# A change to a kernel

A Trainium2 kernel in raw Bass. Each change is traced through the code before it is run; then its result is given, and at the end why.

## The inputs

From the reference program:

~~~python
D_MODEL = 1024
BATCH = 1
SEQ = 512
DEPTH = 1
DILATED_GROUPS = ((128, 1), (512, 4), (2048, 16))
N_ATT_GROUPS = 3
ATT_HEADS_PER_GROUP = 4
ATT_HEAD_DIM = 128
ATT_WIDTH = N_ATT_GROUPS * ATT_HEADS_PER_GROUP * ATT_HEAD_DIM
ATT_OUT_WIDTH = ATT_HEADS_PER_GROUP * ATT_HEAD_DIM
ATT_Q_BLOCK = 128
ROPE_THETA = 500000.0
ROPE_DIMS = ATT_HEAD_DIM // 4
MLSTM_HEADS = 4
MLSTM_WIDTH = D_MODEL
MLSTM_HEAD_DIM = MLSTM_WIDTH // MLSTM_HEADS
MLSTM_CHUNK = 64
CONV_WIDTH = 4
D_FF = ((8 * D_MODEL // 3 + 127) // 128) * 128
RMS_EPS = 1e-6
COL_SIZES = (ATT_WIDTH, ATT_WIDTH, ATT_WIDTH, 2 * MLSTM_WIDTH, MLSTM_WIDTH, MLSTM_WIDTH,
             MLSTM_HEADS, MLSTM_HEADS, D_MODEL, D_MODEL)
IN_WIDTH = 3 * ATT_WIDTH + 4 * MLSTM_WIDTH + 2 * MLSTM_HEADS + 2 * D_MODEL
DEPTH_2 = 2
N_MIXERS = 2
N_HEADS = 16
HEAD_DIM = 64
N_KV_HEADS = 4
GROUP = N_HEADS // N_KV_HEADS
IDX_HEADS = 8
IDX_DIM = 64
TOPK_MAX = 256
Q_BLOCK = 128
ROPE_THETA_2 = 10000.0
CONV_WIDTH_2 = 3
def setup_inputs(seed=0):
    out = dict(first_inputs(seed))
    for name, value in second_inputs(seed + 1).items():
        if name != "x":
            out[name + "_2"] = value
    return out
def setup_inputs(seed=0):
    import zlib
    import numpy as np
    out = dict(_drawn_inputs(seed))
    spreads = {}
    factors = {'conv_b': 8.0,
     'mlstm_i_bias': 64.0,
     'ffn2_post_g': 3.201,
     'norm1_g_2': 6.359,
     'norm2_g_2': 8.0,
     'attn_q_norm_g_2': 8.0,
     'attn_k_norm_g_2': 8.0,
     'idx_k_ln_g_2': 8.0,
     'idx_k_ln_b_2': 8.0}
    for name, (base, spread) in spreads.items():
        noise = np.random.default_rng([zlib.crc32(name.encode()), seed]).standard_normal(out[name].shape)
        drawn = base * np.exp(spread * noise) if base else spread * noise
        out[name] = __import__('jax').numpy.asarray(drawn.astype(out[name].dtype))
    for name, factor in factors.items():
        out[name] = (out[name] * factor).astype(out[name].dtype)
    return out
~~~

## The kernel

This version passes the check below. Parts that the changes do not touch are left out, as marked.

~~~python
from contextlib import ExitStack
import numpy as np
import concourse.bass as bass
from concourse import mybir
F32 = mybir.dt.float32
F32R = mybir.dt.float32r
I32 = mybir.dt.int32
ALU = mybir.AluOpType
ACT = mybir.ActivationFunctionType
AX = mybir.AxisListType
P = 128
T = 512
D = 1024
DK = D // P
FF = 2816
FK = FF // P
EPS = 1e-6
NEG = -3.0e38
MASKED = -1.0e30
NRAW = 4
NSPL = 3
INV_2PI = 0.15915494309189535
PI_A = 6.28125
PI_B = 1.9350051879882812e-03
PI_C = 3.0199157663446332e-07
PI = 3.141592653589793
ROUND = 12582912.0
SIN_MAX = 3.1415925
C_ID, C_ONE, C_EPS, C_INVF, C_LOW, C_TRI, C_B64, C_R1, C_R2, C_SEL = (
    0, 128, 256, 257, 260, 388, 516, 644, 676, 804)
C_N = 1316
# ... lines 32 to 61 left out
    def __init__(self, aps):
        self.aps, self.free, self.n = list(aps), [None] * len(aps), 0
    def take(self):
        i = self.n % len(self.aps)
        self.n += 1
        return i, self.aps[i], self.free[i]
class Queues:
    def __init__(self, sems):
        self.sems = sems
        self.ops = {e: [] for e in ("pe", "act", "dve", "pool", "sp")}
        self.count = {s: 0 for s in sems}
        self.seen = {e: {} for e in self.ops}
    def put(self, eng, fn, a, k, w, sem, step):
        q, seen = self.ops[eng], self.seen[eng]
        for t in w:
            if t is not None and seen.get(t[0], 0) < t[1]:
                seen[t[0]] = t[1]
                q.append(("wait", self.sems[t[0]], t[1]))
        if sem is None:
            q.append(("op", fn, a, k, None, 0))
            return None
        self.count[sem] += step
        q.append(("op", fn, a, k, self.sems[sem], step))
        return (sem, self.count[sem])
    def now(self):
        return [(s, self.count[s]) for s in ("pe", "act", "dve", "pool")]
    def run(self, eng, e):
        for op in self.ops[eng]:
            if op[0] == "wait":
                e.wait_ge(op[1], op[2])
            else:
                ins = op[1](*op[2], **op[3])
                if op[4] is not None:
                    ins.then_inc(op[4], op[5])
class Split:
    def __init__(self, hi, lo):
        self.hi, self.lo, self.tok, self.hi_tok = hi, lo, {}, {}
def program(nc, q, mem, A, out, cst, cs_tab, fm_tab, plan):
    chunks = []
    V, S, G, PE, SP = nc.vector, nc.scalar, nc.gpsimd, nc.tensor, nc.sync
    def dve(fn, *a, w=(), **k):
        return q.put("dve", fn, a, k, w, "dve", 1)
    def act(fn, *a, w=(), **k):
        return q.put("act", fn, a, k, w, "act", 1)
    def pool(fn, *a, w=(), **k):
        return q.put("pool", fn, a, k, w, "pool", 1)
    def mm(o, l, r, start, stop, w=(), done=False):
        return q.put("pe", PE.matmul, (o, l, r), dict(start=start, stop=stop), w, "pe" if done else None, 1)
    def tr(o, i, ident, w=(), done=False):
        return q.put("pe", PE.transpose, (o, i, ident), {}, w, "pe" if done else None, 1)
    def load(o, i, sem, w=(), eng="sp"):
        fn = SP.dma_start if eng == "sp" else G.dma_start
        return q.put(eng, fn, (o, i), {}, w, sem, 16)
    C = mem["C"]
    ident, ones = C[:, C_ID:C_ID + P], C[:, C_ONE:C_ONE + P]
    eps = C[:, C_EPS:C_EPS + 1]
    X, HH, HL, F16 = mem["X"], mem["HH"], mem["HL"], mem["F16"]
    TS = mem["TS"]
    PS = mem["PS"]
    VT, MOD, SM = mem["VT"], mem["MOD"], mem["SM"]
    bfree = [None] * 8
    def bank(b):
        return PS[:, b, :]
    st = dict(use=0, dma=0, spl=0, hold=False, pool=False)
    raw_tok, spl_tok, pe_done = {}, {}, {}
    RAW, WH, WL = mem["RAW"], mem["WH"], mem["WL"]
    def issue_dma(j):
        pieces, nk = plan[j]
        r = j % NRAW
        for c0, ap in pieces:
            n = ap.shape[1]
            tok = load(RAW[:, r, 0:nk, c0:c0 + n], ap.rearrange("(k p) n -> p k n", p=P), f"raw{r}",
                       w=[spl_tok.get(j - NRAW)])
        raw_tok[j] = tok
    def issue_split(j):
        pieces, nk = plan[j]
        r, s = j % NRAW, j % NSPL
        wd = max(c0 + ap.shape[1] for c0, ap in pieces)
        prev = pe_done.get(j - NSPL)
        t = act(S.activation, WH[:, s, 0:nk, 0:wd], RAW[:, r, 0:nk, 0:wd], ACT.Copy, w=[raw_tok[j], prev])
        e, fn = (pool, G.tensor_tensor) if st["pool"] else (dve, V.tensor_tensor)
        spl_tok[j] = e(fn, WL[:, s, 0:nk, 0:wd], RAW[:, r, 0:nk, 0:wd],
                         WH[:, s, 0:nk, 0:wd].bitcast(F32), ALU.subtract, w=[t, raw_tok[j], prev])
    def advance(i):
        while True:
            j = st["dma"]
            if j < len(plan) and j <= i + NRAW and (j < NRAW or j - NRAW in spl_tok):
                issue_dma(j)
                st["dma"] += 1
                continue
            j = st["spl"]
            if not st["hold"] and j < st["dma"] and j < i + NSPL and (j < NSPL or j - NSPL in pe_done):
                issue_split(j)
                st["spl"] += 1
                continue
            break
    def use(pieces, nk):
        i = st["use"]
        st["use"] += 1
        chunks.append((pieces, nk))
        if plan is None:
            return i, WH[:, 0], WL[:, 0], None
        advance(i)
        s = i % NSPL
        return i, WH[:, s], WL[:, s], spl_tok[i]
    def wslice(w, r0, nk, c0, n):
        return [(0, w[r0:r0 + nk * P, c0:c0 + n])]
    background = []
    def pump():
        for g in list(background):
            try:
                next(g)
            except StopIteration:
                background.remove(g)
    def drain():
        while background:
            pump()
    busy = [False] * 8
    def grab(pool_):
        while True:
            for b in pool_:
                if not busy[b]:
                    busy[b] = True
                    pool_.remove(b)
                    pool_.append(b)
                    return b
            yield
    def release(b, t):
        bfree[b] = t
        busy[b] = False
    def fm(pieces, nk, x, kt0, b, first=True, last=True, n=P):
# ... lines 193 to 206 left out
        return t
    def fm_head(chs, x, each=None, after=None):
        used = [use(pieces, DK) for pieces, _ in chs]
        for k in range(DK):
# ... lines 211 to 224 left out
        for _ in chs:
# ... lines 226 to 229 left out
    def tm(pieces, x, b, n, c0=0):
        i, wh, wl, wt = use(pieces, DK)
        for tb in range(4):
            o = PS[:, b, tb * n:(tb + 1) * n]
            ts = slice(tb * P, (tb + 1) * P)
            for k in range(DK):
                w = [wt, x.tok[k]] + ([bfree[b]] if tb == 0 and k == 0 else [])
                mm(o, x.hi[:, k, ts], wh[:, k, c0:c0 + n], k == 0, False, w=w)
                mm(o, x.lo[:, k, ts], wh[:, k, c0:c0 + n], False, False)
                t = mm(o, x.hi[:, k, ts], wl[:, k, c0:c0 + n], False, k == DK - 1, done=tb == 3 and k == DK - 1)
        pe_done[i] = t
        return t
    XR, VS = mem["XR"], mem["VS"]
    def rows(ap):
        if len(ap.shape) == 2:
            return ap.rearrange("a (r c) -> (a r) c", c=P)
        return ap.rearrange("a j (r c) -> (a j r) c", c=P)
# ... lines 247 to 274 left out
    IB, FB = mem["IB"], mem["FB"]
    load(IB[:, :], A["mlstm_i_bias"].rearrange("a h -> h a"), "ib", eng="pool")
    t_ib = load(FB[:, :], A["mlstm_f_bias"].rearrange("a h -> h a"), "ib", eng="pool")
    t_c2 = load(C[:, C_LOW:C_N], cst[:, C_LOW:C_N], "c2", eng="pool")
    def vec(name, k=0):
        c = col[name] + k
        return VT[:, c:c + 1]
# ... lines 282 to 285 left out
    CA, ADA, ASUM = mem["CA"], mem["ADA"], mem["ASUM"]
    ada = dict(n=0, sum=None, read=None, ca=None, mod=None)
    ada_in, ada_done = {}, {}
    def ada_load(m):
        if m < 192:
            c, k = (m // 8) % 12, m % 8
            ada_in[m] = load(ADA[:, m % 2, :], A["ada_w_2"][m // 96][k * P:(k + 1) * P, c * 512:(c + 1) * 512],
                             f"ada{m % 2}", w=[ada_done.get(m - 2)])
    def ada_step():
# ... lines 295 to 307 left out
        if m < 192:
# ... lines 309 to 312 left out
            else:
                src = ADA[:, m % 2, :]
                t = pool(G.tensor_scalar, src, src, CA[:, k:k + 1], None, ALU.mult, w=w)
                t = pool(G.tensor_tensor, ASUM[:, :], ASUM[:, :], src, ALU.add, w=[t])
            ada["sum"] = ada_done[m] = t
            ada_load(m + 2)
        ada["n"] += 1
    for m in range(2):
        ada_load(m)
    sq = Ring([TS[:, 4, :], TS[:, 5, :]])
    nt = Ring([TS[:, i, :] for i in range(4)])
    acc, diag, RC = TS[:, 6, :], TS[:, 7, :], mem["RC"]
    ss = dict(tok=None, n=0, free=None, pre=None, rc=None)
    x_tok = [None] * DK
    RB, CB = 4, 5
    def sqrt_table():
        ss["pre"] = act(S.activation, RC[:, 4:5], eps, ACT.Sqrt, w=[t_c, ss["pre"]])
    def sumsq(src, w, eng="dve"):
        if ss["n"] == 0:
            t0 = act(S.activation, acc, src, ACT.Square, w=list(w) + [ss["free"]])
            ss["tok"] = t0
            sqrt_table()
        else:
            i, ap, fr = sq.take()
            t0 = act(S.activation, ap, src, ACT.Square, w=list(w) + [fr])
            if ss["n"] == DK - 1:
                ss["last"] = i, ap, t0
            else:
                e, fn = (pool, G.tensor_tensor) if eng == "pool" else (dve, V.tensor_tensor)
                ss["tok"] = sq.free[i] = e(fn, acc, acc, ap, ALU.add, w=[t0, ss["tok"]])
        ss["n"] += 1
        return t0
    def column_sums(src, first, last, w):
        for tb in range(4):
            t = q.put("pe", PE.matmul, (PS[:, CB, tb:tb + 1], src[:, tb * P:(tb + 1) * P], ones[:, 0:1]),
                      dict(start=first and tb == 0, stop=last, skip_group_check=True),
                      list(w) + ([bfree[CB]] if first else []), "pe" if tb == 3 else None, 1)
        return t
    def rstd_rows():
        i, ap, t = ss["last"]
        column_sums(acc, True, False, [ss["tok"], t_c])
        t = column_sums(ap, False, True, [t])
        ss["free"], ss["n"] = t, 0
        sq.free[i] = t
        t = act(S.activation, RC[:, 0:4], PS[:, CB, 0:4], ACT.Sqrt, bias=eps, scale=1.0 / D, w=[t, ss["rc"]])
        bfree[CB] = t
        t = dve(V.reciprocal, RC[:, 0:4], RC[:, 0:4], w=[t])
        w = [t] + q.now()
        for tb in range(4):
            t = dve(V.tensor_scalar, diag[:, tb * P:(tb + 1) * P], ident, RC[:, tb:tb + 1], None, ALU.mult, w=w)
        ss["rc"] = t
        if plan is not None and st["use"] < len(plan):
            advance(st["use"])
        return t
    def rstd_bank(t):
        return mm(bank(RB), ones, diag, True, True, w=[t, bfree[RB]], done=True)
    def finish_rstd():
        return rstd_bank(rstd_rows())
    H = Split(HH, HL)
    def normed(t_r, gain, shift=None, t_g=None):
        def each(k):
            i, ap, fr = nt.take()
            t = dve(V.scalar_tensor_tensor, ap, X[:, k, :], gain(k), bank(RB), ALU.mult, ALU.mult, w=[t_r, t_g, x_tok[k], fr])
            bfree[RB] = t
            if shift is None:
                t2 = act(S.activation, HH[:, k, :], ap, ACT.Copy, w=[t])
            else:
                t2 = act(S.activation, HH[:, k, :], ap, ACT.Identity, bias=shift(k), w=[t])
            H.hi_tok[k] = t2
            hi = HH[:, k, :].bitcast(F32)
            if k % 2:
                if shift is not None:
                    t2 = act(S.activation, ap, ap, ACT.Identity, bias=shift(k), w=[t2])
                t3 = pool(G.tensor_tensor, HL[:, k, :], ap, hi, ALU.subtract, w=[t2, t])
            elif shift is None:
                t3 = dve(V.tensor_tensor, HL[:, k, :], ap, hi, ALU.subtract, w=[t2, t])
            else:
                t3 = dve(V.scalar_tensor_tensor, HL[:, k, :], ap, shift(k), hi, ALU.add, ALU.subtract, w=[t2, t])
            nt.free[i] = t3
            H.tok[k] = t3
        return each
    def scaled(k, src, w, gain):
        t = H.hi_tok[k] = act(S.activation, HH[:, k, :], src, ACT.Copy, scale=gain(k), w=w)
        t = H.tok[k] = dve(V.scalar_tensor_tensor, HL[:, k, :], src, gain(k), HH[:, k, :].bitcast(F32),
                           ALU.mult, ALU.subtract, w=[t] + list(w))
        return t
    def split_to(x, k, src, w, cols=slice(0, T)):
        hi, lo = x.hi[:, k, cols], x.lo[:, k, cols]
        t = act(S.activation, hi, src, ACT.Copy, w=w)
        t = dve(V.tensor_tensor, lo, src, hi.bitcast(F32), ALU.subtract, w=[t] + list(w))
        x.tok[k] = t
        return t
    HG = mem["HG"]
    def turn_vectors(g):
        c0, n = sizes[g]
        t = tr(PS[:, 7, c0:c0 + n], VS[0:n, g, :], C[0:n, C_ID:C_ID + n], w=[t_vs[g], t_c, bfree[7]], done=True)
        bfree[7] = dve(V.tensor_copy, VT[:, c0:c0 + n], PS[:, 7, c0:c0 + n], w=[t])
        return bfree[7]
    def turn_x(k):
        b = 1 + k % 4
        for tb in range(4):
            t = tr(PS[:, b, tb * P:(tb + 1) * P], XR[:, tb, k * P:(k + 1) * P], ident,
                   w=[t_x, t_c, bfree[b]], done=tb == 3)
        x_tok[k] = t
    t_v = turn_vectors(0)
    ada["ca"] = act(S.activation, CA[:, :], VT[:, col["c_2"]:col["c_2"] + 8], ACT.Silu, w=[t_v])
    for k in range(4):
        turn_x(k)
    if plan is not None:
        issue_split(0)
        st["spl"] = 1
    def first_tile(k):
        if k == 4 and plan is not None:
            st["hold"] = False
            advance(0)
        b = 1 + k % 4
        t = scaled(k, bank(b), [x_tok[k], t_v], lambda j: vec("ffn1_pre_g", j))
        t = x_tok[k] = dve(V.tensor_copy, X[:, k, :], bank(b), w=[x_tok[k]])
        bfree[b] = t
    def first_sums(k):
        sumsq(X[:, k, :], [x_tok[k]], "pool")
        if k < 4:
            turn_x(k + 4)
    U = Split(mem["UH"], mem["UL"])
    silu_r = Ring([TS[:, 0, :], TS[:, 1, :]])
    prod_r = Ring([TS[:, 2, :], TS[:, 3, :]])
    RS = TS[:, 8, :]
    def ffn_up(wg, wu, each, after=None, heads=2, scale=False, between=None):
        t = {}
        before = q.now()
        order = [(n, w) for n in range(FK) for w in range(2)]
        def chunk(n, w):
            return wslice((wg, wu)[w], 0, DK, n * P, P), (2 * n) % 4 + w
        for key, tok in zip(order, fm_head([chunk(*o) for o in order[:heads]], H, each, after)):
            t[key] = tok
        if scale:
            tr_ = rstd_rows()
            for n, w in order[heads:4]:
                c, b = chunk(n, w)
                t[n, w] = fm(c, DK, H, 0, b)
            tr_ = rstd_bank(tr_)
            t_rs = bfree[RB] = act(S.activation, RS, bank(RB), ACT.Copy, w=[tr_] + before)
        for i in range(2):
            silu_r.free[i], prod_r.free[i] = nt.free[i], nt.free[2 + i]
        for n in range(FK):
            for w in range(2):
                if (n, w) not in t:
                    c, b = chunk(n, w)
                    t[n, w] = fm(c, DK, H, 0, b)
            bg, bu = (2 * n) % 4, (2 * n) % 4 + 1
            i, s_ap, fr = silu_r.take()
            if scale:
                ts_ = bfree[bg] = dve(V.tensor_tensor, s_ap, bank(bg), RS, ALU.mult, w=[t[n, 0], fr, t_rs] + before)
                ts_ = act(S.activation, s_ap, s_ap, ACT.Silu, w=[ts_])
            else:
                ts_ = bfree[bg] = act(S.activation, s_ap, bank(bg), ACT.Silu, w=[t[n, 0], fr] + before)
            j, p_ap, fr = prod_r.take()
            if scale:
                tp = bfree[bu] = dve(V.tensor_tensor, p_ap, RS, bank(bu), ALU.mult, w=[t[n, 1], fr, t_rs])
                tp = dve(V.tensor_tensor, p_ap, p_ap, s_ap, ALU.mult, w=[ts_, tp])
            else:
                tp = bfree[bu] = dve(V.tensor_tensor, p_ap, s_ap, bank(bu), ALU.mult, w=[ts_, t[n, 1], fr])
            silu_r.free[i] = tp
            prod_r.free[j] = split_to(U, n, p_ap, [tp])
            if between and n == 3:
                between()
        for i in range(2):
            nt.free[i], nt.free[2 + i] = silu_r.free[i], prod_r.free[i]
    def ffn_down(wd, n, b):
        for c, nk in ((0, 8), (8, 8), (16, 6)):
            t = fm(wslice(wd, c * P, nk, n * P, P), nk, U, c, b, first=c == 0, last=c == 16)
        return t
    def keep_f(n, b, t, gain):
        t0 = act(S.activation, F16[:, n, :], bank(b), ACT.Copy, scale=gain(n), w=[t] + gk["hg"])
        bfree[b] = sumsq(bank(b), [t, t0])
    def residual_tile(t_r, k, on_pool):
        i, ap, fr = nt.take()
        t = dve(V.tensor_tensor, ap, F16[:, k, :], bank(RB), ALU.mult, w=[t_r, fr])
        bfree[RB] = t
        e, fn = (pool, G.tensor_tensor) if on_pool else (dve, V.tensor_tensor)
        nt.free[i] = x_tok[k] = e(fn, X[:, k, :], X[:, k, :], ap, ALU.add, w=[t])
    def ffn_first(each, after, heads, wg, wu, wd, post, between=None):
        ffn_up(wg, wu, each, after, heads, True, between)
        for n in range(DK):
            keep_f(n, n % 4, ffn_down(wd, n, n % 4), lambda k: HG[:, post + k:post + k + 1])
    def later_vectors():
        for g in range(1, 4):
            t = turn_vectors(g)
        gk["hg"] = []
        for j, name in enumerate(("ffn1_post_g", "ffn2_post_g")):
            gk["hg"].append(dve(V.tensor_scalar, HG[:, 8 * j:8 * j + 8], VT[:, col[name]:col[name] + 8], 0.5, None,
                                ALU.mult, w=[t]))
    gk = {}
    ffn_first(first_tile, first_sums, 1, A["ffn1_w_gate"][0], A["ffn1_w_up"][0], A["ffn1_w_down"][0], 0, later_vectors)
    t_r = finish_rstd()
    for k in range(DK):
        residual_tile(t_r, k, k % 3 > 0)
        sumsq(X[:, k, :], [x_tok[k]])
    t_r = finish_rstd()
    CS1, FMT = mem["CS1"], mem["FMT"]
    before = q.now()
    t_cs = load(CS1[0:32, :], cs_tab, "cs", w=before, eng="pool")
    t_fm = load(FMT[:, :], fm_tab, "fm", w=before, eng="pool")
    w_in = A["w_in"][0]
    SETS = mem["SETS"]
    set_free = [[], []]
    AT, ML, MG = Split(mem["ATH"], mem["ATL"]), Split(mem["MLH"], mem["MLL"]), Split(mem["MGH"], mem["MGL"])
    lb = Ring([0, 1])
    def lbank():
        return lb.take()[1]
    XB = [5, 6]
    def gates():
        ig, xf, nz, lf, cb = (TS[0:4, i, :] for i in range(5))
        t_ig = dve(V.tensor_scalar, ig, PS[0:4, gk["bi"], :], IB[:, 0:1], None, ALU.add, w=[gk["ti"], t_ib] + before)
        bfree[gk["bi"]] = t_ig
        t = dve(V.tensor_scalar, xf, PS[0:4, gk["bf"], :], FB[:, 0:1], None, ALU.add, w=[gk["tf"], t_ib])
        bfree[gk["bf"]] = t
        t1 = act(S.activation, nz, xf, ACT.Abs, w=[t])
        t1 = act(S.activation, nz, nz, ACT.Exp, scale=-1.0, w=[t1])
        t1 = act(S.activation, nz, nz, ACT.Ln, bias=C[0:4, C_ONE:C_ONE + 1], w=[t1])
        t = dve(V.scalar_tensor_tensor, lf, xf, 0.0, nz, ALU.min, ALU.subtract, w=[t1, t])
        t = dve(V.memset, xf, 1.0, w=[t])
        t = dve(V.tensor_tensor_scan, cb, xf, lf, 0.0, ALU.mult, ALU.add, w=[t])
        t_av = dve(V.tensor_tensor, ig, ig, cb, ALU.subtract, w=[t, t_ig])
        gk["mx"] = dve(V.tensor_tensor_scan, MX, ig, ig, 0.0, ALU.max, ALU.max, w=[t_av])
        t = dve(V.tensor_tensor, EM, cb, MX, ALU.add, w=[gk["mx"]])
        gk["em"] = act(S.activation, EM, EM, ACT.Exp, scale=-1.0, w=[t])
        for _ in range(8):
            yield
        b = yield from grab(XB)
        for sb in range(4):
            t = tr(PS[:, b, sb * 4:sb * 4 + 4], ig[:, sb * P:(sb + 1) * P], C[0:4, C_ID:C_ID + 4],
                   w=[t_av, bfree[b]], done=sb == 3)
        t = dve(V.tensor_copy, AVT[:, :], PS[:, b, 0:16], w=[t])
        release(b, t)
        gk["avt"] = t
    MX, EM = TS[0:4, 7, :], TS[0:4, 8, :]
    AVT = mem["AVT"]
    gk["bi"], gk["bf"] = 7, 2
    gk["ti"], gk["tf"] = fm_head(
        [(wslice(w_in, 0, DK, 8704, P), gk["bi"]), (wslice(w_in, 0, DK, 8708, P), gk["bf"])],
        H, normed(t_r, lambda k: vec("mix_pre_g", k)))
    for e in ("pe", "act", "dve", "pool"):
        q.ops[e].append(("wait", q.sems["c2"], t_c2[1]))
    background.append(gates())
    pump()
    nt.free[0:4] = [None] * 4
    rope_t = Ring([TS[:, 5, :], TS[:, 6, :]])
    def rope_first(dst, t, tok, key):
        x = yield from grab(XB)
        t2 = mm(PS[0:32, x, :], C[0:32, C_R1:C_R1 + 32], dst[0:32, :], True, True, w=[t, bfree[x]], done=True)
        i, ap, fr = rope_t.take()
        t3 = dve(V.tensor_tensor, ap[0:32, :], PS[0:32, x, :], CS1[0:32, T:2 * T], ALU.mult, w=[t2, fr, t_cs] + before)
        release(x, t3)
        t4 = dve(V.tensor_tensor, dst[0:32, :], dst[0:32, :], CS1[0:32, 0:T], ALU.mult, w=[t, t2])
        t4 = dve(V.tensor_tensor, dst[0:32, :], dst[0:32, :], ap[0:32, :], ALU.add, w=[t4, t3])
        rope_t.free[i] = t4
        tok[key] = [t, t4]
    def to_tokens(dst, t, tok, key):
        b = yield from grab(XB)
        for tb in range(4):
            t2 = tr(PS[:, b, tb * P:(tb + 1) * P], dst[:, tb * P:(tb + 1) * P], ident, w=[t, bfree[b]], done=tb == 3)
        t2 = act(S.activation, dst, bank(b), ACT.Copy, w=[t2])
        release(b, t2)
        tok[key] = [t2]
    def att_project(hd, s, tok):
        free = set_free[s]
        for g in range(3):
            for which, base in ((0, 0), (1, 1536), (2, 3072)):
                key = 2 * g + which if which < 2 else 6 + g
                dst = SETS[:, s, key, :]
                b = lbank()
                t = fm(wslice(w_in, 0, DK, base + (4 * g + hd) * P, P), DK, H, 0, b)
                t = act(S.activation, dst, bank(b), ACT.Copy, w=[t] + free)
                bfree[b] = t
                background.append((rope_first if which < 2 else to_tokens)(dst, t, tok, key))
    sm_n = [0]
    def small():
        c = sm_n[0] % 32
        sm_n[0] += 1
        return SM[:, 2 * c:2 * c + 1]
    pt_r = Ring([TS[:, 3, :], TS[:, 4, :]])
    att = dict(s_free=[bfree[2], bfree[3], bfree[4]], p_free=None)
    SCALE = float(P) ** -0.5
    def attention(hd, s, tok):
# ... lines 598 to 600 left out
        for tb in range(4):
            W = (tb + 1) * P
# ... lines 603 to 669 left out
    def mlstm(hd, s, tok):
# ... lines 671 to 727 left out
        for _ in range(3):
# ... lines 729 to 734 left out
        for c in range(2):
            t2 = dve(V.scalar_tensor_tensor, hm[c], hm[c], vec("mlstm_head_g", 2 * hd + c), dn, ALU.mult, ALU.mult, w=[t] + tq)
            t2 = dve(V.tensor_tensor, hm[c], hm[c], SETS[:, s, 6 + c, :], ALU.mult, w=[t2] + tok[6 + c])
            t2 = split_to(ML, 2 * hd + c, hm[c], [t2])
        set_free[s] = [t2, tn[1]]
    tok = None
    for n in range(8):
        todo, tok = tok, {}
        if todo is not None:
            background.append((attention if n <= 4 else mlstm)((n - 1) % 4, (n - 1) % 2, todo))
        (att_project if n < 4 else ml_project)(n % 4, n % 2, tok)
        drain()
    background.append(mlstm(3, 1, tok))
    wa, wm = A["w_att_branch"][0], A["w_mlstm_branch"][0]
    T1 = mem["T1"]
    before = q.now()
    gate_r = Ring([SETS[:, 0, 8, :], CS1[:, 0:T], CS1[:, T:2 * T]])
    t1_tok = []
    def gated_branch(n, gc, w, x, nk, b):
        t = fm(wslice(w_in, 0, DK, gc + n * P, P), DK, H, 0, b)
        i, ap, fr = gate_r.take()
        t = act(S.activation, ap, bank(b), ACT.Sigmoid, w=[t, fr] + before)
        bfree[b] = t
        b2 = lbank()
        t2 = fm(wslice(w, 0, nk, n * P, P), nk, x, 0, b2)
        return i, ap, t, b2, t2
    for n in range(DK):
        i, ap, t, b2, t2 = gated_branch(n, 8712, wa, AT, 4, lbank())
# ... lines 763 to 766 left out
    before = q.now()
    gate_r = Ring([TS[:, i, :] for i in range(4)])
    for n in range(DK):
        i, ap, t, b2, t2 = gated_branch(n, 9736, wm, ML, 8, lbank())
        t = dve(V.tensor_tensor, ap, ap, bank(b2), ALU.mult, w=[t, t2])
        bfree[b2] = t
        t = dve(V.tensor_tensor, ap, ap, T1[:, n, :], ALU.add, w=[t, t1_tok[n]])
        gate_r.free[i] = split_to(MG, n, ap, [t] + before)
    w_out = A["w_out"][0]
    for n in range(DK):
        keep_f(n, n % 4, fm(wslice(w_out, 0, DK, n * P, P), DK, MG, 0, n % 4), lambda k: vec("mix_post_g", k))
    nt.free[0:4] = gate_r.free
    t_r = finish_rstd()
    def second_tile(k):
        residual_tile(t_r, k, False)
        scaled(k, X[:, k, :], [x_tok[k]], lambda j: vec("ffn2_pre_g", j))
    ffn_first(second_tile, lambda k: sumsq(X[:, k, :], [x_tok[k]], "pool"), 2, A["ffn2_w_gate"][0], A["ffn2_w_up"][0], A["ffn2_w_down"][0], 8)
    t_r = finish_rstd()
    for k in range(DK):
        residual_tile(t_r, k, k % 3 > 0)
        sumsq(X[:, k, :], [x_tok[k]])
    def mods(l, j, t):
        o = 96 + 16 * l + 8 * j
        sh, gt = 48 * l + 24 * j, 48 * l + 24 * j + 16
        g0 = col[("norm1_g_2", "norm2_g_2")[j]] + 8 * l
        t = dve(V.scalar_tensor_tensor, MOD[:, o:o + 8], MOD[:, sh + 8:sh + 16], 1.0, VT[:, g0:g0 + 8],
                ALU.add, ALU.mult, w=[t])
        return (t, lambda k: MOD[:, o + k:o + k + 1], lambda k: MOD[:, sh + k:sh + k + 1],
                lambda k: MOD[:, gt + k:gt + k + 1])
    while ada["n"] <= 192:
        ada_step()
    t_mod = ada["mod"]
    t_g, gain, shift, gate = mods(0, 0, t_mod)
    POSI = mem["POSI"]
    t_pos = load(POSI[:, :], A["positions_2"][0:1, :].to_broadcast([P, T]), "pos", w=q.now(), eng="pool")
    t_r = finish_rstd()
    w_att = A["attn_w_in_2"][0]
    head_banks = [lbank(), lbank()]
    head_toks = fm_head(list(zip([[(0, w_att[:, 2048:2112]), (64, w_att[:, 2048:2112])],
                                  wslice(w_att, 0, DK, 1536, P)], head_banks)),
                        H, normed(t_r, gain, shift, t_g))
    QT, KD, VV, QI, KI = mem["QT"], mem["KD"], mem["VV"], mem["QI"], mem["KI"]
    MASK, WI, SCW = mem["MASK"], mem["WI"], mem["SCW"]
    O = Split(mem["OH"], mem["OL"])
    B64 = C[:, C_B64:C_B64 + P]
    before = q.now()
    xr = Ring([TS[:, 0, :], TS[:, 1, :], ADA[:, 0, :], ADA[:, 1, :]])
    s2r = Ring([TS[:, 2, :], TS[:, 7, :], ASUM[:, :]])
    rr = Ring([TS[:, 3, :], TS[:, 4, :]])
    t_ki, t_qi, t_q, t_k, t_vv = {}, {}, {}, {}, {}
    def rope(x_ap, i, t_x_, dst, toks, key):
        b = yield from grab(XB)
        t = mm(bank(b), C[:, C_R2:C_R2 + P], x_ap, True, True, w=[t_x_, bfree[b]], done=True)
        j, ap, fr = rr.take()
        t2 = dve(V.tensor_tensor, ap, bank(b), sinT, ALU.mult, w=[t, fr, t_cs2])
        release(b, t2)
        t3 = pool(G.tensor_tensor, dst, x_ap, cosT, ALU.mult, w=[t, t_x_, t_cs2] + before)
        t3 = dve(V.tensor_tensor, dst, dst, ap, ALU.add, w=[t3, t2])
        rr.free[j] = xr.free[i] = t3
        xr_busy[i] = False
        toks[key] = t3
    xr_busy = [False] * 4
    def take_x():
        while xr_busy[xr.n % 4]:
            pump()
        i, x, fr = xr.take()
        xr_busy[i] = True
        return i, x, fr
    def project(c0, scale=1.0, head=None):
        if head is None:
            b = lbank()
            t = fm(wslice(w_att, 0, DK, c0, P), DK, H, 0, b)
        else:
            b, t = head_banks[head], head_toks[head]
        i, x, fr = take_x()
        t2 = act(S.activation, x, bank(b), ACT.Copy, scale=scale, w=[t, fr] + before)
        bfree[b] = t2
        return i, x, b, t, t2
    def index_key(i, x, t):
        xbk = yield from grab(XB)
        t2 = mm(bank(xbk), B64, x, True, True, w=[t, bfree[xbk]], done=True)
        t = dve(V.scalar_tensor_tensor, x, bank(xbk), -1.0 / 64.0, x, ALU.mult, ALU.add, w=[t2, t])
        release(xbk, t)
        j, s2, fr = s2r.take()
        t2 = act(S.activation, s2, x, ACT.Square, w=[t, fr] + before)
        yield
        xbk = yield from grab(XB)
        t2 = mm(bank(xbk), B64, s2, True, True, w=[t2, bfree[xbk]], done=True)
        t2 = act(S.activation, s2, bank(xbk), ACT.Sqrt, bias=eps, scale=1.0 / 64.0, w=[t2])
        release(xbk, t2)
        t2 = dve(V.reciprocal, s2, s2, w=[t2])
        t = dve(V.tensor_tensor, x, x, s2, ALU.mult, w=[t, t2])
        s2r.free[j] = t
        t = dve(V.tensor_scalar, x, x, vec("idx_k_ln_g_2"), vec("idx_k_ln_b_2"), ALU.mult, ALU.add, w=[t])
        for _ in range(5):
            yield
        yield from rope(x, i, t, KI[:, :], t_ki, 0)
    st["pool"] = True
    i, x, b, _, t_xi = project(2048, head=0)
    first_qi = project(1536, head=1)
    CS2 = mem["CS2"]
    pf, ang, kr, tmp = (mem["CST"][:, i, :] for i in range(4))
    cosT, sinT = CS2[:, 0, :], CS2[:, 1, :]
    t = dve(V.tensor_copy, pf, POSI[:, :], w=[t_pos] + before)
    t_pf = t
# ... lines 872 to 877 left out
    t2 = dve(V.tensor_scalar, ang, ang, PI / 2, None, ALU.add, w=[t1])
    t2 = dve(V.tensor_scalar, tmp, ang, PI, -2.0 * PI, ALU.is_gt, ALU.mult, w=[t2])
    t2 = dve(V.tensor_tensor, ang, ang, tmp, ALU.add, w=[t2])
    t2 = dve(V.tensor_scalar, cosT, ang, SIN_MAX, -SIN_MAX, ALU.min, ALU.max, w=[t2])
    t1 = act(S.activation, sinT, sinT, ACT.Sin, w=[t1, t2])
    t_cs2 = act(S.activation, cosT, cosT, ACT.Sin, w=[t2])
    before = q.now()
    background.append(index_key(i, x, t_xi))
    for c in range(4):
        i, x, b, _, t = project(1536 + c * P) if c else first_qi
        background.append(rope(x, i, t, QI[:, c, :], t_qi, c))
        if c == 1:
            b = lbank()
            t = tm(wslice(w_att, 0, DK, 2112, 8), H, b, 8)
            t_wi = dve(V.tensor_scalar, WI[:, :], PS[:, b, 0:32], float(8 ** -0.5 * 64 ** -0.5), None, ALU.mult, w=[t] + before)
            bfree[b] = t_wi
    t_mask = [None] * 4
    tri = C[:, C_TRI:C_TRI + P]
    rel = Ring([TS[:, 5, :], TS[:, 6, :]])
    sring = Ring([2, 3, 4])
    M8 = mem["M8"]
    GT, EQ = TS[:, 8, :], SCW[:, 2, :]
    def indexer():
        while len(t_qi) < 4 or len(t_ki) < 1:
            yield
        t_mask[0] = dve(V.tensor_scalar, MASK[:, 0, 0:P], tri, MASKED, None, ALU.max, w=before)
        for tb in range(1, 4):
            W = (tb + 1) * P
            ts = slice(tb * P, (tb + 1) * P)
            sc, wk = SCW[:, 0, 0:W], SCW[:, 1, 0:W]
            for h in range(8):
                b = sring.take()[1]
                r = slice(64 * (h % 2), 64 * (h % 2) + 64)
                t = mm(PS[:, b, 0:W], QI[r, h // 2, ts], KI[r, 0:W], True, True, w=[t_qi[h // 2], t_ki[0], bfree[b]], done=True)
                wi = WI[:, tb * 8 + h:tb * 8 + h + 1]
                if h == 0:
                    ta = dve(V.tensor_scalar, sc, PS[:, b, 0:W], 0.0, wi, ALU.max, ALU.mult, w=[t, t_wi] + before)
                    bfree[b] = ta
                else:
                    j, ap, fr = rel.take()
                    t = act(S.activation, ap[:, 0:W], PS[:, b, 0:W], ACT.Relu, w=[t, fr] + before)
                    bfree[b] = t
                    ta = dve(V.scalar_tensor_tensor, sc, ap[:, 0:W], wi, sc, ALU.mult, ALU.add, w=[t, ta])
                    rel.free[j] = ta
                yield
            ta = dve(V.tensor_tensor, sc[:, W - P:W], sc[:, W - P:W], tri, ALU.add, w=[ta])
            src = sc
            for n in range(16):
                ta = dve(V.max, M8[:, :], src, w=[ta])
                if n < 15:
                    ta = dve(V.match_replace, wk, M8[:, :], src, -3.4e38, w=[ta])
                    src = wk
                if n % 2:
                    yield
            cnt, need = small(), small()
            thr = M8[:, 7:8]
            gt, eq, pf_ = GT[:, 0:W], EQ[:, 0:W], wk
            ta = dve(V.tensor_scalar, gt, sc, thr, None, ALU.is_gt, ALU.add, accum_out=cnt, w=[ta] + before)
            tn_ = dve(V.tensor_scalar, need, cnt, -1.0, 128.0, ALU.mult, ALU.add, w=[ta])
            te_ = dve(V.tensor_scalar, eq, sc, thr, None, ALU.is_equal, w=[ta])
            te_ = dve(V.tensor_tensor_scan, pf_, eq, eq, 0.0, ALU.add, ALU.bypass, w=[te_])
            te_ = dve(V.scalar_tensor_tensor, eq, pf_, need, eq, ALU.is_le, ALU.mult, w=[te_, tn_])
            te_ = dve(V.tensor_tensor, gt, gt, eq, ALU.add, w=[te_])
            t_mask[tb] = dve(V.tensor_scalar, MASK[:, tb, 0:W], gt, -1.0, -MASKED, ALU.add, ALU.mult, w=[te_])
            yield
    ix = indexer()
    background.append(ix)
    def q_tile(c, i, x, t, j, s2, t2):
        for tb in range(4):
            o = tb * 16 + 2 * c
            t2 = mm(PS[:, 7, o:o + 2], s2[:, tb * P:(tb + 1) * P], B64[:, 0:P:64], True, True, w=[t2, bfree[7]], done=tb == 3)
        s2r.free[j] = t_rq[0] = t2
        yield from rope(x, i, t, QT[:, c, :], t_q, c)
    def k_tile(c, i, x, t, j, s2, t2):
        xbk = yield from grab(XB)
        t2 = mm(bank(xbk), B64, s2, True, True, w=[t2, bfree[xbk]], done=True)
        t2 = act(S.activation, s2, bank(xbk), ACT.Sqrt, bias=eps, scale=1.0 / 64.0, w=[t2])
        release(xbk, t2)
        t2 = dve(V.reciprocal, s2, s2, w=[t2])
        t = dve(V.tensor_tensor, x, x, s2, ALU.mult, w=[t, t2])
        s2r.free[j] = t
        for _ in range(5):
            yield
        kt, tk = mem["KT"][:, c, :], {}
        yield from rope(x, i, t, kt, tk, 0)
        for j in range(2):
# ... lines 964 to 966 left out
    def v_tile(c, x, i, t):
        b = yield from grab(XB)
        for tb in range(4):
            t2 = tr(PS[:, b, tb * P:(tb + 1) * P], x[:, tb * P:(tb + 1) * P], ident, w=[t, bfree[b]], done=tb == 3)
        t2 = act(S.activation, VV[:, :, c * P:(c + 1) * P], bank(b).rearrange("p (t n) -> p t n", t=4), ACT.Copy, w=[t2] + before)
        release(b, t2)
        xr.free[i] = t2
        xr_busy[i] = False
        t_vv[c] = t2
    t_rq = [None]
    for c in range(2):
        i, x, b, t, t2 = project(1280 + c * P)
        background.append(v_tile(c, x, i, t2))
    for fn, n, c0, gname in ((k_tile, 2, 1024, "attn_k_norm_g_2"), (q_tile, 8, 0, "attn_q_norm_g_2")):
        for c in range(n):
            i, x, b, t, t2 = project(c0 + c * P, vec(gname))
            j, s2, fr = s2r.take()
            t3 = act(S.activation, s2, bank(b), ACT.Square, w=[t, t2, fr] + before)
            bfree[b] = t3
# ... lines 986 to 991 left out
    RQ = mem["RQ"]
    t = act(S.activation, RQ[:, :], PS[:, 7, 0:64], ACT.Sqrt, bias=eps, scale=1.0 / 64.0, w=[t_rq[0]])
    bfree[7] = t
# ... lines 995 to 997 left out
    PT = [F16[:, 4 * i:4 * i + 4, :].rearrange("p s (a b t) -> p s a b t", a=2, b=2) for i in range(2)]
    pt_free = [None, None]
    before = q.now()
    def probs(tb, g, i4):
        h = 4 * g + i4
        W = (tb + 1) * P
# ... lines 1004 to 1012 left out
        bfree[b] = t
# ... lines 1014 to 1019 left out
    def turned(tb, g, i4, j, ap, t):
        b = xb2.take()[1]
        for sb in range(tb + 1):
            t2 = tr(PS[:, b, sb * P:(sb + 1) * P], ap[:, sb * P:(sb + 1) * P], ident, w=[t, bfree[b]], done=sb == tb)
        pr_r.free[j] = t2
        t2 = act(S.activation, PT[g % 2][:, 0:tb + 1, i4 % 2, i4 // 2, :],
                 PS[:, b, 0:(tb + 1) * P].rearrange("p (s t) -> p s t", t=P), ACT.Copy, w=[t2, pt_free[g % 2]] + before)
        bfree[b] = t2
        return t2
    def values(tb, g, t):
        for par in range(2):
            for sb in range(tb + 1):
                t2 = mm(PS[64 * par:64 * par + 64, 7, 0:256], VV[:, sb, g * 64:(g + 1) * 64],
                        PT[g % 2][:, sb, par, :, :].rearrange("p b t -> p (b t)"), sb == 0, sb == tb,
                        w=[t, t_vv[g // 2], bfree[7]], done=par == 1 and sb == tb)
        t = t2
        for i2 in range(2):
            t = split_to(O, 2 * g + i2, PS[:, 7, i2 * P:(i2 + 1) * P], [t2, t], cols=slice(tb * P, (tb + 1) * P))
        bfree[7] = t
        pt_free[g % 2] = t2
# ... lines 1040 to 1042 left out
    AHEAD, LATE = 5, 3
# ... lines 1044 to 1056 left out
    def gated(n, b, t, gate_):
        x_tok[n] = dve(V.scalar_tensor_tensor, X[:, n, :], bank(b), gate_(n), X[:, n, :], ALU.mult, ALU.add, w=[t, x_tok[n]])
        bfree[b] = x_tok[n]
        sumsq(X[:, n, :], [x_tok[n]])
# ... lines 1061 to 1063 left out
    def ffn_second(l):
        t_g, gain, shift, gate = mods(l, 1, t_mod)
        ffn_up(A["ffn_w_gate_2"][l], A["ffn_w_up_2"][l], normed(finish_rstd(), gain, shift, t_g))
        for n in range(DK):
            t = ffn_down(A["ffn_w_down_2"][l], n, n % 4)
            gated(n, n % 4, t, gate)
    ffn_second(0)
    t_g, gain, shift, gate = mods(1, 0, t_mod)
    t_r = finish_rstd()
    CV = Split(mem["CVH"], mem["CVL"])
    wc = A["conv_w_in_2"][0]
    def three(n):
        return [wslice(wc, 0, DK, j * D + n * P, P) for j in (1, 2, 0)]
    head_toks = fm_head(list(zip(three(0)[:2], (0, 1))), H, normed(t_r, gain, shift, t_g))
    head_toks.append(fm(three(0)[2], DK, H, 0, 2))
    before = q.now()
# ... lines 1080 to 1086 left out
        bfree[bs[0]] = t
        t = dve(V.tensor_tensor, z, z, bank(bs[1]), ALU.mult, w=[t, tt[1]])
        bfree[bs[1]] = t
# ... lines 1090 to 1096 left out
        bfree[bs[2]] = t
# ... lines 1098 to 1102 left out
    OUT = mem["OUT"]
    before = q.now()
    for tb in range(4):
        for half in range(2):
            b = (2 * tb + half) % 4
            for j in range(4):
                k = half * 4 + j
                t = tr(PS[:, b, j * P:(j + 1) * P], X[:, k, tb * P:(tb + 1) * P], ident, w=[x_tok[k], bfree[b]], done=j == 3)
            t = dve(V.tensor_copy, OUT[:, tb, half * 512:(half + 1) * 512], bank(b), w=[t] + before)
            bfree[b] = t
# ... lines 1113 to 1115 left out
def build(nc, A, out, cst, cs_tab, fm_tab):
    with ExitStack() as ctx:
        base = 16512
        top = [base]
        def at(name, shape, dt, off):
            return nc.alloc_sbuf_tensor_at(name, shape, dt, offset=off)
        def new(name, shape, dt=F32):
            n = 4
            for s in shape[1:]:
                n *= s
            off = top[0]
            top[0] += (n + 31) // 32 * 32
            return at(name, shape, dt, off)
# ... lines 1129 to 1138 left out
        def over(name, shape, dt, off):
            mem[name] = at(name, shape, dt, uo + off)
# ... lines 1141 to 1143 left out
        over("ATL", [P, 4, T], F32R, 8192)
        over("MLH", [P, 8, T], F32R, 16384)
        over("MLL", [P, 8, T], F32R, 32768)
        over("SETS", [P, 2, 9, T], F32, 49152)
        over("FMT", [P, 3 * T], F32, 16384)
        over("T1", [P, 8, T], F32, 49152)
        over("CS1", [P, 2 * T], F32, 86016)
        over("MGH", [P, 8, T], F32R, 49152)
        over("MGL", [P, 8, T], F32R, 65536)
        over("CST", [P, 4, T], F32, 67712)
        over("QT", [P, 8, T], F32, 0)
        over("KD", [P, 4, T], F32, 16384)
        over("VV", [P, 4, 256], F32, 24576)
        over("QI", [P, 4, T], F32, 28672)
        over("KI", [P, T], F32, 36864)
        over("MASK", [P, 4, T], F32, 38912)
        over("WI", [P, 32], F32, 47104)
        over("RQ", [P, 64], F32, 47232)
        over("OH", [P, 8, T], F32R, 51328)
        over("OL", [P, 8, T], F32R, 67712)
        over("KT", [P, 2, T], F32, 51328)
        over("SCW", [P, 3, T], F32, 55424)
        over("CS2", [P, 2, T], F32, 84096)
        over("POSI", [P, T], I32, 0)
        over("CVH", [P, 8, T], F32R, 0)
        over("CVL", [P, 8, T], F32R, 16384)
        over("OUT", [P, 4, D], F32, 0)
        mem["RAW"] = new("RAW", [P, NRAW, DK, P])
        mem["WH"] = new("WH", [P, NSPL, DK, P], F32R)
        mem["WL"] = new("WL", [P, NSPL, DK, P], F32R)
        mem["C"] = new("C", [P, C_N])
        mem["TS"] = new("TS", [P, 9, T])
        mem["ADA"] = new("ADA", [P, 2, 512])
        mem["ASUM"] = new("ASUM", [P, 512])
        mem["RC"] = new("RC", [P, 8])
        mem["VT"] = new("VT", [P, 304])
# ... lines 1180 to 1187 left out
        mem["PS"] = ctx.enter_context(nc.psum_tensor("PS", [P, 8, 512], F32))
        names = ["pe", "act", "dve", "pool", "c", "c2", "x", "vs0", "vs1", "vs2", "vs3", "ib", "cs", "fm", "pos", "out", "ada0", "ada1"] + [f"raw{i}" for i in range(NRAW)]
        sems = {n: ctx.enter_context(nc.semaphore(f"s_{n}")) for n in names}
        plan = program(nc, Queues(sems), mem, A, out, cst, cs_tab, fm_tab, None)
# ... lines 1192 to 1195 left out
        def _(e):
            q.run("sp", e)
        @block.gpsimd
        def _(e):
            q.run("pool", e)
        @block.scalar
        def _(e):
            q.run("act", e)
        @block.vector
        def _(e):
            q.run("dve", e)
        @block.tensor
        def _(e):
            q.run("pe", e)
_INS = ['x', 'ffn1_pre_g', 'ffn1_w_gate', 'ffn1_w_up', 'ffn1_w_down', 'ffn1_post_g', 'mix_pre_g', 'w_in', 'conv_w',
        'conv_b', 'mlstm_i_bias', 'mlstm_f_bias', 'mlstm_head_g', 'w_att_branch', 'w_mlstm_branch', 'w_out',
        'mix_post_g', 'ffn2_pre_g', 'ffn2_w_gate', 'ffn2_w_up', 'ffn2_w_down', 'ffn2_post_g', 'c_2', 'positions_2',
        'ada_w_2', 'ada_b_2', 'norm1_g_2', 'norm2_g_2', 'attn_w_in_2', 'attn_q_norm_g_2', 'attn_k_norm_g_2',
        'idx_k_ln_g_2', 'idx_k_ln_b_2', 'attn_w_out_2', 'conv_w_in_2', 'conv_w_2', 'conv_w_out_2', 'ffn_w_gate_2',
        'ffn_w_up_2', 'ffn_w_down_2']
def kernel(**inputs):
    import concourse.bacc as _bacc
    from concourse.bass_utils import run_bass_kernel_spmd as _run
    nc = _bacc.Bacc("TRN2", target_bir_lowering=False, num_devices=1)
    arrays, args = {}, {}
    for name in _INS:
        a = np.ascontiguousarray(inputs[name])
        arrays[f"in_{name}"] = a
        args[name] = nc.dram_tensor(f"in_{name}", a.shape, mybir.dt.from_np(a.dtype), kind="ExternalInput").ap()
    cst, cs_tab, fm_tab = constants()
    extra = []
    for name, a in (("const_tab", cst), ("const_rot", cs_tab), ("const_band", fm_tab)):
        arrays[name] = a
        extra.append(nc.dram_tensor(name, a.shape, F32, kind="ExternalInput").ap())
    out = nc.dram_tensor("out_x", (1, T, D), F32, kind="ExternalOutput").ap()
# ... lines 1231 to 1234 left out
~~~

## The check

Each version is built for the chip and then run in the instruction-level simulator with its race detector on. The run must end, and the outputs must be finite and agree with the reference within bounds. A version can fail by a data race, a semaphore race, a deadlock, NaN or inf, wrong values, a read of memory that it has not written, or a refusal by the build. The simulator fills memory that was never written with NaN and refuses most reads of bytes that still belong to an earlier tile.

## Change 1, to the kernel above

~~~diff
--- before.py
+++ after.py
@@ -370,7 +370,8 @@
         return rstd_bank(rstd_rows())
     H = Split(HH, HL)
     def normed(t_r, gain, shift=None, t_g=None):
-        def each(k):
+        begun = {}
+        def begin(k):
             i, ap, fr = nt.take()
             t = dve(V.scalar_tensor_tensor, ap, X[:, k, :], gain(k), bank(RB), ALU.mult, ALU.mult, w=[t_r, t_g, x_tok[k], fr])
             bfree[RB] = t
@@ -379,6 +380,12 @@
             else:
                 t2 = act(S.activation, HH[:, k, :], ap, ACT.Identity, bias=shift(k), w=[t])
             H.hi_tok[k] = t2
+            begun[k] = i, ap, t, t2
+        def each(k):
+            for j in ((0, 1) if k == 0 else (k + 1,)):
+                if j < DK:
+                    begin(j)
+            i, ap, t, t2 = begun[k]
             hi = HH[:, k, :].bitcast(F32)
             if k % 2:
                 if shift is not None:
@@ -425,14 +432,18 @@
         if k == 4 and plan is not None:
             st["hold"] = False
             advance(0)
-        b = 1 + k % 4
-        t = scaled(k, bank(b), [x_tok[k], t_v], lambda j: vec("ffn1_pre_g", j))
-        t = x_tok[k] = dve(V.tensor_copy, X[:, k, :], bank(b), w=[x_tok[k]])
-        bfree[b] = t
+        for j in ((0, 1) if k == 0 else (k + 1,)):
+            if j < DK:
+                b = 1 + j % 4
+                bfree[b] = x_tok[j] = dve(V.tensor_copy, X[:, j, :], bank(b), w=[x_tok[j]])
+        scaled(k, X[:, k, :], [x_tok[k], t_v], lambda j: vec("ffn1_pre_g", j))
     def first_sums(k):
-        sumsq(X[:, k, :], [x_tok[k]], "pool")
+        late_sums(k)
         if k < 4:
             turn_x(k + 4)
+    def late_sums(k):
+        for j in ([k - 1] if k else []) + ([k] if k == DK - 1 else []):
+            sumsq(X[:, j, :], [x_tok[j]], "pool")
     U = Split(mem["UH"], mem["UL"])
     silu_r = Ring([TS[:, 0, :], TS[:, 1, :]])
     prod_r = Ring([TS[:, 2, :], TS[:, 3, :]])
@@ -491,6 +502,12 @@
         bfree[RB] = t
         e, fn = (pool, G.tensor_tensor) if on_pool else (dve, V.tensor_tensor)
         nt.free[i] = x_tok[k] = e(fn, X[:, k, :], X[:, k, :], ap, ALU.add, w=[t])
+    def residual(t_r):
+        for k in range(DK + 2):
+            if k < DK:
+                residual_tile(t_r, k, k % 3 > 0)
+            if k > 1:
+                sumsq(X[:, k - 2, :], [x_tok[k - 2]])
     def ffn_first(each, after, heads, wg, wu, wd, post, between=None):
         ffn_up(wg, wu, each, after, heads, True, between)
         for n in range(DK):
@@ -505,9 +522,7 @@
     gk = {}
     ffn_first(first_tile, first_sums, 1, A["ffn1_w_gate"][0], A["ffn1_w_up"][0], A["ffn1_w_down"][0], 0, later_vectors)
     t_r = finish_rstd()
-    for k in range(DK):
-        residual_tile(t_r, k, k % 3 > 0)
-        sumsq(X[:, k, :], [x_tok[k]])
+    residual(t_r)
     t_r = finish_rstd()
     CS1, FMT = mem["CS1"], mem["FMT"]
     before = q.now()
@@ -527,15 +542,19 @@
         bfree[gk["bi"]] = t_ig
         t = dve(V.tensor_scalar, xf, PS[0:4, gk["bf"], :], FB[:, 0:1], None, ALU.add, w=[gk["tf"], t_ib])
         bfree[gk["bf"]] = t
+        yield
         t1 = act(S.activation, nz, xf, ACT.Abs, w=[t])
         t1 = act(S.activation, nz, nz, ACT.Exp, scale=-1.0, w=[t1])
         t1 = act(S.activation, nz, nz, ACT.Ln, bias=C[0:4, C_ONE:C_ONE + 1], w=[t1])
         t = dve(V.scalar_tensor_tensor, lf, xf, 0.0, nz, ALU.min, ALU.subtract, w=[t1, t])
         t = dve(V.memset, xf, 1.0, w=[t])
+        for _ in range(4):
+            yield
         t = dve(V.tensor_tensor_scan, cb, xf, lf, 0.0, ALU.mult, ALU.add, w=[t])
         t_av = dve(V.tensor_tensor, ig, ig, cb, ALU.subtract, w=[t, t_ig])
         gk["mx"] = dve(V.tensor_tensor_scan, MX, ig, ig, 0.0, ALU.max, ALU.max, w=[t_av])
         t = dve(V.tensor_tensor, EM, cb, MX, ALU.add, w=[gk["mx"]])
+        yield
         gk["em"] = act(S.activation, EM, EM, ACT.Exp, scale=-1.0, w=[t])
         for _ in range(8):
             yield
@@ -778,13 +797,13 @@
     nt.free[0:4] = gate_r.free
     t_r = finish_rstd()
     def second_tile(k):
-        residual_tile(t_r, k, False)
+        for j in ((0, 1) if k == 0 else (k + 1,)):
+            if j < DK:
+                residual_tile(t_r, j, False)
         scaled(k, X[:, k, :], [x_tok[k]], lambda j: vec("ffn2_pre_g", j))
-    ffn_first(second_tile, lambda k: sumsq(X[:, k, :], [x_tok[k]], "pool"), 2, A["ffn2_w_gate"][0], A["ffn2_w_up"][0], A["ffn2_w_down"][0], 8)
+    ffn_first(second_tile, late_sums, 2, A["ffn2_w_gate"][0], A["ffn2_w_up"][0], A["ffn2_w_down"][0], 8)
     t_r = finish_rstd()
-    for k in range(DK):
-        residual_tile(t_r, k, k % 3 > 0)
-        sumsq(X[:, k, :], [x_tok[k]])
+    residual(t_r)
     def mods(l, j, t):
         o = 96 + 16 * l + 8 * j
         sh, gt = 48 * l + 24 * j, 48 * l + 24 * j + 16
@@ -811,7 +830,7 @@
     B64 = C[:, C_B64:C_B64 + P]
     before = q.now()
     xr = Ring([TS[:, 0, :], TS[:, 1, :], ADA[:, 0, :], ADA[:, 1, :]])
-    s2r = Ring([TS[:, 2, :], TS[:, 7, :], ASUM[:, :]])
+    s2r = Ring([TS[:, 2, :], ASUM[:, :]])
     rr = Ring([TS[:, 3, :], TS[:, 4, :]])
     t_ki, t_qi, t_q, t_k, t_vv = {}, {}, {}, {}, {}
     def rope(x_ap, i, t_x_, dst, toks, key):
@@ -896,7 +915,7 @@
     rel = Ring([TS[:, 5, :], TS[:, 6, :]])
     sring = Ring([2, 3, 4])
     M8 = mem["M8"]
-    GT, EQ = TS[:, 8, :], SCW[:, 2, :]
+    GT, EQ = TS[:, 8, :], TS[:, 7, :]
     def indexer():
         while len(t_qi) < 4 or len(t_ki) < 1:
             yield
@@ -927,8 +946,7 @@
                 if n < 15:
                     ta = dve(V.match_replace, wk, M8[:, :], src, -3.4e38, w=[ta])
                     src = wk
-                if n % 2:
-                    yield
+                yield
             cnt, need = small(), small()
             thr = M8[:, 7:8]
             gt, eq, pf_ = GT[:, 0:W], EQ[:, 0:W], wk
@@ -1150,7 +1168,7 @@
         over("CS1", [P, 2 * T], F32, 86016)
         over("MGH", [P, 8, T], F32R, 49152)
         over("MGL", [P, 8, T], F32R, 65536)
-        over("CST", [P, 4, T], F32, 67712)
+        over("CST", [P, 4, T], F32, 67968)
         over("QT", [P, 8, T], F32, 0)
         over("KD", [P, 4, T], F32, 16384)
         over("VV", [P, 4, 256], F32, 24576)
@@ -1159,11 +1177,11 @@
         over("MASK", [P, 4, T], F32, 38912)
         over("WI", [P, 32], F32, 47104)
         over("RQ", [P, 64], F32, 47232)
-        over("OH", [P, 8, T], F32R, 51328)
-        over("OL", [P, 8, T], F32R, 67712)
-        over("KT", [P, 2, T], F32, 51328)
-        over("SCW", [P, 3, T], F32, 55424)
-        over("CS2", [P, 2, T], F32, 84096)
+        over("OH", [P, 8, T], F32R, 51584)
+        over("OL", [P, 8, T], F32R, 67968)
+        over("KT", [P, 2, T], F32, 51584)
+        over("SCW", [P, 2, T], F32, 47488)
+        over("CS2", [P, 2, T], F32, 84352)
         over("POSI", [P, T], I32, 0)
         over("CVH", [P, 8, T], F32R, 0)
         over("CVL", [P, 8, T], F32R, 16384)
~~~

### Trace

1. Hunks in order:
 - `normed`: `begin(k)` split off; `nt` slots TS0-3, bank RB=4, HH.
 - `first_tile`: copy bank→X one tile ahead; `scaled` reads X.
 - `first_sums`/`late_sums`: the sums run one tile late.
 - `residual`: `sumsq` lags by two tiles; used twice.
 - `gates`: extra yields between its TS0-4, TS7, TS8 operations.
 - `second_tile`: `residual_tile` one tile ahead.
 - `s2r`: 3 slots become TS2 and ASUM; EQ moves from SCW[2] to TS7.
 - `indexer`: a yield after each of 16 rounds.
 - Offsets: CST, OH, OL, KT, SCW (2 slots), CS2 move.

2. `normed`. At k=0, `begin(0)` and `begin(1)` run; each k then begins k+1; at k=7, j=8 is skipped. Eight takes in all. Can slot k+1 be taken before its free token exists? With four slots, `begin(4)` runs inside `each(3)` and reuses tile 0's slot, whose `nt.free[i] = t3` was set in `each(0)`. `begin(7)` in `each(6)` reuses tile 3's slot, set in `each(3)`. Closed. The HH write waits only on the DVE token `t`, but that follows `t_r`, built after `w = [t] + q.now()` in `rstd_rows`, so older PE reads of HH are done. For odd k the in-place `act(... ap, ap ... bias=shift(k), w=[t2])` follows the HH activation, and `t3` waits on the new `t2`.

3. `first_tile`. At k=0, X0 and X1 are copied from banks 1 and 2; at k=3, X4 from bank 1; at k=6, X7 from bank 4. Does `x_tok[4]` exist by `first_tile(3)`? `first_sums(0)` calls `turn_x(4)`. Its transposes wait on `bfree[1]`, the copy of tile 0, set in `first_tile(0)`. Likewise `turn_x(7)`, from `first_sums(3)`, uses bank 4, freed by the copy of tile 3 emitted at k=2. The loop of `fm_head` is partly left out; the existing reuse of four banks already needs `after` to follow `each` closely, and one tile of extra lead still leaves three trips.

4. Is a bank released too soon now that `bfree[b]` is the copy only? `scaled` no longer reads the bank; both its operations read X and wait on `x_tok[k]`, which by then is the copy's DVE token. The DVE operation gets `[t] + list(w)`, so its read of freshly written X is guarded. The Trainium skill's VectorE page warns that a same-engine read after write needs a semaphore wait; here one is given. Values are unchanged, being an fp32 copy.

5. `late_sums`: k=0 gives nothing, k=1 gives tile 0, k=4 gives tile 3, k=7 gives tiles 6 and 7. That is eight calls, so `ss["n"] == DK - 1` is met on tile 7 before `rstd_rows`. `residual`: k runs 0 to 9, `sumsq` at k=2 does tile 0, at k=9 tile 7. Also eight. The X tokens are set earlier in each case. The `sq` slots are freed inside `sumsq` itself.

6. `second_tile`: tiles 0 and 1 at k=0, tile 7 at k=6. `residual_tile` sets `nt.free[i]` at once, so running ahead loses no token. `scaled` waits on `x_tok[k]`. `bfree[RB]` ends as tile 7's read, and `rstd_bank` waits on it.

7. `gates`. The first `pump()` now stops after the two bank reads. Are banks 7 and 2 released before `s_free=[bfree[2], ...]` is taken? Both `bfree` lines precede the first yield. Later parts touch TS0-4, 7, 8 while `att_project` runs; its printed writes go to SETS, `rope_t` (TS5, TS6) and banks from `lbank` and XB, so there is no overlap. `nt.free` being reset to None reaches no later `nt` user, since `nt.free[0:4] = gate_r.free` replaces it first.

8. `pt_r` uses TS3 and TS4, which are `lf` and `cb`. Could attention start first? Attention is appended at n=1, after `drain()` at the end of n=0, and `drain` runs until `background` is empty, so the gates' reads are emitted before. The writes in attention are left out; any wait there on a DVE result emitted in attention covers the gates, since the `dve` count then includes them. `gk["em"]` and `gk["avt"]` are also set by that drain, well before `mlstm`. Inside `gates`, `memset` of `xf` follows an operation that waited on `t1`, so the Abs read is over.

9. `s2r` with two slots has no busy flag, unlike `xr`. Is a slot retaken before its generator has stored a token? `index_key` takes slot 0 and frees it after one yield; four QI and two V projections lie before tile K1 needs it. K0 takes slot 1, K1 slot 0, Q0 slot 1. `q_tile` and `k_tile` set `s2r.free[j]` in their first `next`, with no yield before, because `grab` only yields if a bank is busy and every printed user releases within the same step. So one pump between a tile and the second after it suffices. The interior of `fm` and the end of the tile loop are left out, so the pump call is not printed there. The generators' many bare yields and `drain` only at loop ends are written for pumping inside projections; two projections lie in that gap.

10. EQ in TS7. Former holders: `diag`, and slot 1 of the old `s2r`, now removed. `diag`'s PE read is before `before = q.now()`, waited for by the DVE in the indexer. The next `diag` write carries `q.now()`. Printed rings use TS0, 1, 2, 3, 4, 5, 6 and GT has TS8, so TS7 is alone. EQ operands start at partition 0, as GT and `wk` do.

11. More yields: about 25 per `tb` instead of 17. M8 and `wk` belong to the indexer only, and every `max`/`match_replace` carries `ta`. Could attention start before the indexer ends? The emission of `probs` is partly left out. The old SCW (55424) lay under old OH tile 2 (51328+4096), whose ACT write waits only on its `values` inputs, so the kernel needed the indexer finished before then; no printed line counts its yields.

12. Offsets: WI 47104+128=47232; RQ +256=47488; SCW 47488+4096=51584; KT 51584 to 55680; OH 51584 to 67968; OL to 84352; CS2 to 88448, below CS1's end 90112. CST 67968 to 76160 stays clear of SCW, KT and CS2. SCW now lies over MLL's tail and MGH's head, whose PE reads precede `before`. SCW index 2 is used no more in printed lines.

13. Weighing: no fault was followed to a failure. The riskiest new access is the `s2r` reuse at distance two, closed by `s2r.free[j] = t_rq[0] = t2` in the first step of `q_tile` and by its counterpart in `k_tile`, given a pump in each projection. Next is the early copy of tile 4, closed by `turn_x(k + 4)` in `first_sums`. The forecast is that the version passes.

Verdict before the run: it passes the check (chance of passing: 87 in 100).

### Result

The version passed the check.

## Why change 1 passed

A near version failed with a data race:

~~~text
PsumBankConflict: PSUM bank conflict (core 0): DVE READ(PS) and the earlier Activation READ(PS) both use PSUM bank 1, partitions 0-31, and nothing orders them: the earlier instruction is Activation instruction #3 and engine DVE is only synchronized with Activation instructions through #2.
Prior Instruction I-2697 : ACT Activation wait:S[s_pe]>=2 out=[dt.float32r@HH_50_set:[[4096, 128], [1, 512]]] in=[dt.float32@PS_set+512:[[4096, 128], [1, 512]], 0, dt.float32@VT_94_set:[[304, 128], [1, 1]], 0] func=ActivationFunctionType.Copy  update:S[s_act]++1
[cut]
~~~

From that version to this one:

~~~diff
--- before.py
+++ after.py
@@ -433,8 +433,9 @@
             st["hold"] = False
             advance(0)
-        b = 1 + k % 4
-        t = x_tok[k]
-        x_tok[k] = dve(V.tensor_copy, X[:, k, :], bank(b), w=[t])
-        bfree[b] = scaled(k, bank(b), [t, t_v], lambda j: vec("ffn1_pre_g", j))
+        for j in ((0, 1) if k == 0 else (k + 1,)):
+            if j < DK:
+                b = 1 + j % 4
+                bfree[b] = x_tok[j] = dve(V.tensor_copy, X[:, j, :], bank(b), w=[x_tok[j]])
+        scaled(k, X[:, k, :], [x_tok[k], t_v], lambda j: vec("ffn1_pre_g", j))
     def first_sums(k):
         late_sums(k)
@@ -830,5 +831,5 @@
     before = q.now()
     xr = Ring([TS[:, 0, :], TS[:, 1, :], ADA[:, 0, :], ADA[:, 1, :]])
-    s2r = Ring([TS[:, 2, :], TS[:, 7, :], ASUM[:, :]])
+    s2r = Ring([TS[:, 2, :], ASUM[:, :]])
     rr = Ring([TS[:, 3, :], TS[:, 4, :]])
     t_ki, t_qi, t_q, t_k, t_vv = {}, {}, {}, {}, {}
@@ -915,5 +916,5 @@
     sring = Ring([2, 3, 4])
     M8 = mem["M8"]
-    GT, EQ = TS[:, 8, :], SCW[:, 2, :]
+    GT, EQ = TS[:, 8, :], TS[:, 7, :]
     def indexer():
         while len(t_qi) < 4 or len(t_ki) < 1:
@@ -1168,5 +1169,5 @@
         over("MGH", [P, 8, T], F32R, 49152)
         over("MGL", [P, 8, T], F32R, 65536)
-        over("CST", [P, 4, T], F32, 67712)
+        over("CST", [P, 4, T], F32, 67968)
         over("QT", [P, 8, T], F32, 0)
         over("KD", [P, 4, T], F32, 16384)
@@ -1177,9 +1178,9 @@
         over("WI", [P, 32], F32, 47104)
         over("RQ", [P, 64], F32, 47232)
-        over("OH", [P, 8, T], F32R, 51328)
-        over("OL", [P, 8, T], F32R, 67712)
-        over("KT", [P, 2, T], F32, 51328)
-        over("SCW", [P, 3, T], F32, 55424)
-        over("CS2", [P, 2, T], F32, 84096)
+        over("OH", [P, 8, T], F32R, 51584)
+        over("OL", [P, 8, T], F32R, 67968)
+        over("KT", [P, 2, T], F32, 51584)
+        over("SCW", [P, 2, T], F32, 47488)
+        over("CS2", [P, 2, T], F32, 84352)
         over("POSI", [P, T], I32, 0)
         over("CVH", [P, 8, T], F32R, 0)
~~~

The place most easily broken is `first_tile`, which moves the X copy ahead of the scaling. What keeps it right is `scaled(k, X[:, k, :], [x_tok[k], t_v], ...)`: its ACT and DVE operations read SBUF and wait on the copy's token. The DVE `tensor_copy` is thus the only printed reader of the bank after the transposes, and `bfree[b]` is that copy's token, so `turn_x(k + 4)` waits for it.

The near version emitted the copy first with `w=[t]`, then called `scaled(k, bank(b), [t, t_v], ...)`. Both read the bank after the PE token with no order between them. The message shows the ACT half: wait `s_pe`>=2, input `PS_set+512`, which is bank 1 and so tile 0. The DVE half is cut off. It is likely the copy, because `scaled`'s own DVE read waits on the ACT token.

The rule comes from the message, and the Trainium skill's PSUM page agrees: a ScalarE read and a VectorE read of one bank and quadrant collide unless ordered.

The kernel before change 1 put the copy after `scaled` on the DVE queue, so the wait on ACT inside `scaled` ordered it.

The trace in hindsight. Step 4 decided it: after the copy, both operations of `scaled` read X. It asked only about early release and did not name the DVE/ACT read pair; step 13 ranked other risks higher.

Step 5 is false in "The `sq` slots are freed inside `sumsq` itself": that holds for tiles 1 to 6, but tile 7's slot is freed in `rstd_rows`, by `sq.free[i] = t`. Step 9 is false in "four QI and two V projections": `first_qi` precedes `background.append(index_key(i, x, t_xi))`, so three QI projections follow, with two V and K0. Step 10 is false in "Former holders: `diag`, and slot 1": `MX` held `TS[0:4, 7, :]` too, three printed holders in all.

Steps 3, 8, 9 and 11 leaned on left-out lines (`fm_head`, attention, `fm`, `probs`), and step 10's "TS7 is alone" covers printed rings only. The pass settles the two-slot `s2r`, TS7 and offset doubts for this simulator run, not for a chip.

To carry over. When a change moves a DVE copy out of PSUM ahead of an ACT operation on the same tile, check that ACT no longer reads that bank or that one of the two waits on the other: two reads of one bank and quadrant by different engines also conflict.
